# A change to a kernel

A Trainium2 kernel in Tile. Each change is traced through the code before it is run; then its result is given, and at the end why.

## The inputs

From the reference program:

~~~python
D_MODEL = 1024
BATCH = 1
SEQ = 256
DEPTH = 1
DEC_BATCH = 8
DEC_SEQ = 4
PAST_LEN = 2048
PAGE_SIZE = 128
D_CONV = D_MODEL // 2
CONV_WIDTH = 31
D_SSM = D_MODEL // 2
SSM_GROUP = 16
SSM_GROUPS = D_SSM // SSM_GROUP
SSM_STATE = 64
N_EXPERTS = 32
TOP_K = 4
D_FF = D_MODEL
SWIGLU_LIMIT = 7.0
SWIGLU_ALPHA = 1.702
DT_MIN = 1e-3
DT_MAX = 1e-1
LN_EPS = 1e-5
DN_ALPHA = (2 * DEPTH) ** 0.25
DN_BETA = (8 * DEPTH) ** -0.25
IN_COLS = 2 * D_CONV + D_SSM + 2 * D_MODEL
kernel_name = "gated_conv_s5_moe_decoder_step"
_first_inputs = setup_inputs
_narrow_inputs = setup_inputs
~~~

The reference program's inputs, by name, type and shape:

~~~text
x_prompt: float32 [1, 256, 1024]
x_sample: float32 [8, 4, 1024]
state_conv: float32 [1, 8, 30, 512]
state_ssm_re: float32 [1, 8, 32, 64]
state_ssm_im: float32 [1, 8, 32, 64]
c_prompt: float32 [1, 1024]
c_sample: float32 [8, 1024]
w_ada: float32 [1, 1024, 6144]
b_ada: float32 [1, 6144]
w_in: float32 [1, 1024, 3584]
b_in: float32 [1, 3584]
w_dw: float32 [1, 31, 512]
b_dw: float32 [1, 512]
conv_ln_g: float32 [1, 512]
conv_ln_b: float32 [1, 512]
w_pw: float32 [1, 512, 1024]
b_pw: float32 [1, 1024]
lam_re: float32 [1, 32, 64]
lam_im: float32 [1, 32, 64]
log_dt: float32 [1, 32]
b_re: float32 [1, 32, 64, 16]
b_im: float32 [1, 32, 64, 16]
c_re: float32 [1, 32, 16, 64]
c_im: float32 [1, 32, 16, 64]
d_skip: float32 [1, 32, 16]
w_sv: float32 [1, 512, 1024]
b_sv: float32 [1, 1024]
w_sg: float32 [1, 512, 1024]
b_sg: float32 [1, 1024]
w_out: float32 [1, 1024, 1024]
b_out: float32 [1, 1024]
ln1_g: float32 [1, 1024]
ln1_b: float32 [1, 1024]
w_router: float32 [1, 1024, 32]
b_router: float32 [1, 32]
w1: float32 [1, 32, 1024, 2048]
b1: float32 [1, 32, 2048]
w2: float32 [1, 32, 1024, 1024]
b2: float32 [1, 32, 1024]
ln2_g: float32 [1, 1024]
ln2_b: float32 [1, 1024]
~~~

## The kernel

This version passes the check below. Parts that the changes do not touch are left out, as marked.

~~~python
import concourse.bass as bass
from concourse import mybir
F32 = mybir.dt.float32
I32 = mybir.dt.int32
U32 = mybir.dt.uint32
BF16 = mybir.dt.bfloat16
F32R = mybir.dt.float32r
AF = mybir.ActivationFunctionType
ALU = mybir.AluOpType
PSUM = bass.MemoryType.PSUM
P = 128
LEAD, KEEP = 2, 4
ON = {"B00": "V", "B01": "V", "B20": "V", "B21": "V", "B31": "V", "C10": "V", "C11": "V", "C20": "V", "C21": "V", "C30":
      "V", "C31": "V", "C40": "V", "C41": "V", "H2": "G", "L11": "V", "M0": "G", "M1": "G", "M2": "G", "R00": "V", "R01": "G",
      "R11": "G", "R21": "G", "R31": "G", "T00": "V", "T01": "A", "T02": "V", "T03": "A", "T10": "V", "T11": "A", "T20": "V",
      "T21": "A", "T30": "V", "T32": "V", "U01": "A", "U02": "V", "U03": "V", "U11": "A", "U12": "V", "U22": "V", "U23": "V",
      "U30": "G", "U32": "V", "W0": "V", "W2": "V", "W4": "V", "a0": "G", "a2": "G", "b01": "V", "b02": "V", "b03": "V", "b11":
      "V", "b20": "V", "b21": "V", "b22": "V", "b23": "V", "b30": "G", "b32": "G", "b33": "V", "g2": "G", "l2": "G", "l5": "G",
      "l6": "G", "m5": "V", "m7": "V", "n31": "G", "n33": "G", "n51": "G", "o0": "V", "o2": "V", "o3": "V", "o6": "V", "o7": "V",
      "p2": "G", "p6": "G", "pw4": "V", "q10": "G", "q11": "G", "q12": "G", "q15": "G", "q2": "G", "q5": "G", "q9": "G", "s1":
      "G", "sg2": "G", "sv0": "G", "x0": "V", "x1": "V", "x2": "V", "x3": "V", "y00": "A", "y10": "A", "y12": "A", "y21": "V",
      "y22": "A", "y31": "V", "z0": "V", "z1": "V", "z2": "V", "z3": "V", "z4": "V", "z6": "V"}
ORDER = """C3 w0 C2 C0 W0 C1 s0 s1 w1 W1 s2 w2 W2 s3 U0 g0 U1 U3 U2 w3 m t C4 a0 D3 W3 S0 r m D1 S1 S2 L0 D1 R0 L1 R1 m m g1 R2 a1 T m
# ... lines 24 to 27 left out
MED = {"hh0": 0, "mg0": 0, "hh1": 1, "mg1": 1, "cb": 2, "mgh0": 2, "cs": 3, "mgh1": 3, "bb": 4, "H0": 4, "ge": 4, "sq": 4,
       "vh": 4, "xsq0": 4, "H1": 5, "yh": 5, "xa0": 5, "zs": 6, "rs": 6, "xa1": 6, "U": 7, "sv2": 7,
       "xsq1": 7, "b1m": 2, "v": 8, "hm0": 8, "scr": 7, "r4": 9, "yx": 9, "hm1": 9}
SBUF = 212 * 1024 - 4352
MAGIC = 12582912.0
TWO_PI = 6.283185
ALPHA = 2.0 ** 0.25
EPS = 1e-5
ENG = mybir.EngineType
NE = 32
NB = 9
TAIL = 0
NONE = 512
class Mem:
    def __init__(self, nc, size):
        nc.alloc_sbuf_tensor("sbuf", (P, size // 4), F32, side="right")
        self.nc, self.base, self.size, self.n = nc, nc.sbuf_top, size, 0
    def at(self, off, shape, dt, name):
        self.n += 1
        return self.nc.alloc_sbuf_tensor_at(f"{name}.{self.n}", list(shape), dt, offset=self.base + off)[:]
class Region:
    def __init__(self, mem, lo, hi):
        self.mem, self.lo, self.hi, self.tags = mem, lo, hi, {}
    def take(self, size):
        o = self.lo
        self.lo += -(-size // 32) * 32
        assert self.lo <= self.hi, (self.lo, self.hi)
        return o
    def reserve(self, tag, size, bufs=1):
        if tag not in self.tags:
            self.tags[tag] = [self.take(size) for _ in range(bufs)]
        return self.tags[tag]
    def tile(self, shape, dt, name, tag=None, bufs=1):
        size = 2 if dt == BF16 else 4
        for n in shape[1:]:
            size *= n
        o = self.reserve(tag or name, size, bufs)
        o.append(o.pop(0))
        return self.mem.at(o[-1], shape, dt, name)
class Slots:
    def __init__(self, mem, offs, words):
        self.mem, self.ready, self.words, self.held = mem, list(offs), words, {}
    def get(self, name, at=0):
        assert self.ready and name not in self.held, (name, list(self.held))
        self.held[name] = self.ready.pop(self.ready.index(at) if at else 0)
        return self.view(name, name)
    def view(self, name, new, lo=0, n=None):
        return self.mem.at(self.held[name] + 4 * lo, (P, n or self.words), F32, new)
    def free(self, *names):
        self.ready += [self.held.pop(n) for n in names]
def front(tc, A, O, cst, wr, mo, ms, fp, pm, hp, hl, h2, h2d, cm, posm, cnt, modd, rsc, b1h):
# ... lines 79 to 82 left out
    def psum(name, bufs=4, tag="mm"):
        return pm.tile([P, 512], F32, tag=tag, bufs=bufs, name=name)
    def tr(name):
        return psum(name, 3, "tr")
    def small(shape, name, dt=F32, r=fp):
        return r.tile(shape, dt, name)
    o = fp.take(2240)
    early, late = (Region(fp.mem, o, o + 2240) for _ in range(2))
    def med(name, shape=(4, 288), low=None):
        n = 1
        for d in shape:
            n *= d
        t = (ms.view(name, low) if low else ms.get(name, mo[MED[name]]))[:, 0:n]
        if len(shape) == 2:
            return t.rearrange("p (a b) -> p a b", a=shape[0])
        return t.rearrange("p (a b c) -> p a b c", a=shape[0], b=shape[1])
    def part(name, new, i, n):
        return ms.view(name, f"{new}{i}", 288 * n * i, 288 * n).rearrange("p (a b) -> p a b", a=n)
    def h512(name):
        return fp.tile([P, 512], F32, tag="sg", bufs=2, name=name)
    def split(x, hi, lo, e=nc.vector):
        nc.scalar.copy(hi.bitcast(F32R), x)
        e.tensor_tensor(lo.bitcast(F32R), x, hi, op=ALU.subtract)
    def on(key, least="V"):
        return {"V": V, "G": g, "A": nc.scalar}[ON.get(key, least)]
    def cp(key, out, in_, least="A"):
        e = on(key, least)
        (e.copy if e is nc.scalar else e.tensor_copy)(out, in_)
    def wsplit(name, x, half, k, e):
        hi = fp.tile([P, 1024], F32, tag="hi", bufs=3, name=f"{name}h{half}")
        lo = wr.view(name, f"{name}l{half}", 1024 * half, 1024)
        split(x[:, 1024 * half:1024 * half + 1024], hi, lo, e)
        return [y.rearrange("p (k n) -> p k n", k=k) for y in (hi, lo)]
    def mm3(out, w, x, ks=None, late=False):
        n = len(w)
        for k in ks or range(n):
            (wh, wl), (xh, xl) = ([a.bitcast(F32R) for a in p] for p in (w[k], x[k]))
            nc.tensor.matmul(out, wh, xh, start=k == 0, stop=False)
            nc.tensor.matmul(out, wh, xl, start=False, stop=False)
            if not late:
                nc.tensor.matmul(out, wl, xh, start=False, stop=k == n - 1)
        for k in range(n) if late else ():
            nc.tensor.matmul(out, w[k][1].bitcast(F32R), x[k][0].bitcast(F32R), start=False, stop=k == n - 1)
    def tp(out, in_):
        n = in_.shape[0]
        nc.tensor.transpose(out, in_, ident[0:n, 0:n])
    q = nc.scalar
    g = nc.gpsimd
    V = nc.vector
# ... lines 132 to 135 left out
    def load_ada0(k):
        wada.append(slot(f"wada0_{k}"))
        nc.sync.dma_start(wada[k], A["w_ada"][0, k * P:(k + 1) * P, 0:2048])
# ... lines 139 to 159 left out
    def vcol(n, j):
        return vt[:, off[n] + j:off[n] + j + 1]
    def vcols(n, k=8):
        return vt[:, off[n]:off[n] + k]
# ... lines 164 to 170 left out
    def mod_k(ps, k, w):
        for c in range(4):
            nc.tensor.matmul(ps[32 * c:32 * c + 32, :], cT[:, k, :], w[:, c * 512:c * 512 + 512],
                             start=k == 0, stop=k == 7, tile_position=(0, 32 * c))
    def mod_end(gi, m):
        pt = tr(f"tm{gi}")
        for i in range(4):
            tp(pt[:, i * P:i * P + P], m[:, i * P:i * P + P])
        o = small([P, 16, 9], f"md{gi}")
        tt(o.rearrange("p (c i) s -> p c i s", c=4), pt.rearrange("p (i c s) -> p c i s", i=4, c=4)[:, :, :, 0:9],
           vt[:, 16 * gi:16 * gi + 16].rearrange("p (c i) -> p c i", c=4).unsqueeze(3).to_broadcast([P, 4, 4, 9]), op=ALU.add)
        return o
# ... lines 183 to 199 left out
    def frac(x, tmp):
        V.tensor_scalar(tmp, x, MAGIC, None, op0=ALU.add)
        V.tensor_scalar(tmp, tmp, MAGIC, None, op0=ALU.subtract)
        tt(x, x, tmp, op=ALU.subtract)
# ... lines 204 to 237 left out
    def bc16(x):
        return x.unsqueeze(2).to_broadcast([P, 16, 16])
# ... lines 240 to 245 left out
    Q = [slot("Qre").rearrange("p (a s c) -> p a s c", a=16, s=4),
# ... lines 247 to 257 left out
    G = ((slice(0, 64), slice(0, 16)), (slice(64, 128), slice(16, 32)))
# ... lines 259 to 280 left out
    H = [med(f"H{i}", (16, 73)) for i in range(2)]
# ... lines 282 to 284 left out
    W = [slot(f"W{i}").rearrange("p (a q) -> p a q", a=16) for i in range(2)]
    def w_tr(n, ps):
        i, j = n // 4, n % 4
        for a in range(4):
            tp(ps[:, a * P:a * P + P], Q[i][:, 4 * j + a].rearrange("p s c -> p (s c)"))
        return n, ps
    def w_out(n, ps):
        i, j = n // 4, n % 4
        cp(f"W{n}", W[i][:, 4 * j:4 * j + 4], ps.rearrange("p (a q) -> p a q", a=4))
# ... lines 294 to 315 left out
    def weights():
        for nm in ORDER:
# ... lines 318 to 323 left out
            elif s == "q":
                yield nm, "w_in", 6 + j // 2, j % 2, 8
            elif s == "o" and j % 2 == 0:
                for n in ("sg", "sv"):
                    yield f"{n}{j}", f"w_{n}", j // 4, j // 2 % 2, 4
            elif s == "p" and j in (0, 2, 4, 6):
                yield f"pw{j}", "w_pw", j // 4, j // 2 % 2, 4
        for j in range(8):
            yield f"o{j}", "w_out", j // 2, j % 2, 8
    loads, nw, seen, md_n = [], 0, set(), 0
    for nm in ORDER:
        if nm == "m" and md_n % 9 < 8:
            loads.append((nw, 1, "w_ada", 8 + md_n // 9 * 8 + md_n % 9))
        md_n += nm == "m"
# ... lines 338 to 340 left out
    for i, (nm, n, b, *_) in enumerate(halves):
        if (n, b) not in seen:
            seen.add((n, b))
            loads.append((i - LEAD, 0, n, b))
# ... lines 345 to 347 left out
    def pump(n=None, b=None):
        while loads and (len(wr.ready) > KEEP or n and (n, b) not in loaded):
            m, i = loads.pop(0)
            t = loaded[m, i] = slot(f"{m}{i}")
            nc.sync.dma_start(t, A[m][i] if m != "w_ada" else A[m][0, i % 8 * P:(i % 8 + 1) * P, i // 8 * 2048:(i // 8 + 1) * 2048])
        return loaded.get((n, b))
    ws, todo, half = {}, iter(halves), {}
    def ahead(n=1):
        for _ in range(n):
            x = next(todo, None)
            if x:
                nm, n_, b, h, k = x
                ws[nm] = wsplit(f"{n_}{b}", pump(n_, b), h, k, on(nm, "G" if nm[0] in "po" else "V")) + [f"{n_}{b}"]
    def used(j):
        n = ws.pop(j)[2]
        half[n] = half.get(n, 0) + 1
        if half[n] == 2:
            wr.free(n)
# ... lines 366 to 369 left out
    for k in range(10):
        if k < 8:
# ... lines 372 to 375 left out
            else:
                e.tensor_scalar(x, x, md0[:, 8 + k, 0:1], md0[:, k, 0:1], op0=ALU.mult, op1=ALU.add)
        if k % 2 and k > 2:
            n = (k - 3) // 2
            split(hp[n], hh[n // 2][:, n % 2 * 2:n % 2 * 2 + 2], hl[n], on(f"M{n}"))
# ... lines 381 to 396 left out
    def proj(nm, x=hx, ps=None, ks=None):
        ps = ps or psum(f"z{nm}")
        h, l, _ = ws[nm]
        mm3(ps[:, 0:288], [(h[:, k], l[:, k]) for k in range(8)], x, ks, nm == "s0")
        if not ks or 7 in ks:
            used(nm)
        return ps[:, 0:288]
    ahead(3)
    cb = med("cb", (4, 286))
    cs = med("cs", (4, 8, 34))
# ... lines 407 to 412 left out
    U = med("U", (16, 72))
    X = {}
    def st_s(j):
        ps = proj(f"s{j}")
        nc.scalar.activation(zs[:, j], ps, AF.Identity, bias=vcol("b_in", 8 + j))
        ahead()
    def st_w(n):
        X[f"w{n}"] = [w_tr(i, tr(f"tW{i}")) for i in (2 * n, 2 * n + 1)]
    def st_W(n):
        for x in X[f"w{n}"]:
            w_out(*x)
        if n == 3:
            wr.free("Qre", "Qim")
    def st_C(k):
        make_cl(k)
        if k == 4:
            wr.free("pb")
            ms.free("s4a", "s4b")
    def st_U(r):
        for s in range(4):
            o = U.rearrange("p (j r) n -> p r j n", r=4)[32 * s:32 * s + 32, r]
            i_ = zs.rearrange("p j (n s) -> p s j n", s=4)[32 * r:32 * r + 32, s]
            cp(f"U{r}{s}", o, i_, "G" if s % 2 else "A")
    def st_g(j):
        pg = proj(f"g{j}")
        X["sg"] = h512(f"sgl{j}")[:, 0:288]
        nc.scalar.activation(X["sg"], pg, AF.Sigmoid, bias=vcol("b_in", 4 + j))
        ahead()
    def st_a(j):
        pa, sg = proj(f"a{j}"), X["sg"]
        V.scalar_tensor_tensor(cb[:, j, 30:286], pa[:, 0:256], vcol("b_in", j), sg[:, 0:256], op0=ALU.add, op1=ALU.mult)
        V.scalar_tensor_tensor(cs[:, j, :, 30:34], pa[:, 256:288].rearrange("p (s i) -> p s i", i=4), vcol("b_in", j),
                               sg[:, 256:288].rearrange("p (s i) -> p s i", i=4), op0=ALU.add, op1=ALU.mult)
        ahead()
    def st_e(_):
        g.dma_start(O["conv_s"], cs[:, :, :, 4:34])
        g.dma_start(O["conv_p"], cb[:, :, 256:286])
    v = []
    def vt_(j):
        if not v:
            v.append(med("v"))
        return v[0][:, j, 0:256] if isinstance(j, int) else v[0][:, j, 0:256]
    def conv2(j):
        V.tensor_scalar(vt_(j), cb[:, j, 0:256], wd[:, 0, j:j + 1], vcol("b_dw", j), op0=ALU.mult, op1=ALU.add)
        yield
        for k in range(1, 31):
            V.scalar_tensor_tensor(vt_(j), cb[:, j, k:k + 256], wd[:, k, j:j + 1], vt_(j), op0=ALU.mult, op1=ALU.add)
            yield
    def conv1(j, n):
        for k in range(31):
            t = fp.tile([P, n, 256], F32, tag="tap", bufs=2, name=f"tap{k}") if k else vt_(slice(j, j + n))
            for i in range(n):
                nc.scalar.activation(t[:, i], cb[:, j + i, k:k + 256], AF.Identity, scale=wd[:, k, j + i:j + i + 1],
                                     bias=0.0 if k else vcol("b_dw", j + i))
            if k:
                g.tensor_tensor(vt_(slice(j, j + n)), vt_(slice(j, j + n)), t, op=ALU.add)
            yield
    taps = {"D": (x for j in range(2) for x in conv2(j)), "A": conv1(2, 2)}
    def st_D(n):
        for _ in range(n):
            next(taps["D"], None)
    def st_A(n):
        for _ in range(n):
            next(taps["A"], None)
    vs = small([P, 4, 8, 4], "vs")
    def st_x(i):
        w = X[f"x{i}"] = slot(f"win{i}")
        t = w[:, 0:992].rearrange("p (s i k) -> p s i k", s=8, i=4)
        c = cs[:, i]
        c = bass.AP(tensor=c.tensor, offset=c.offset, ap=[c.ap[0], [34, 8], [1, 4], [1, 31]])
        w = wd[:, :, i].unsqueeze(1).unsqueeze(1).to_broadcast([P, 8, 4, 31])
        on(f"x{i}", "G").tensor_tensor(t, c, w, op=ALU.mult)
    def st_X(i):
        t = X[f"x{i}"][:, 0:992].rearrange("p (s i k) -> p s i k", s=8, i=4)
        V.tensor_reduce(vs[:, i], t, axis=mybir.AxisListType.X, op=ALU.add)
        wr.free(f"win{i}")
    gts = {}
    def gt(j):
        j = (j + 8) % 16
        if j // 6 not in gts:
            gts[j // 6] = slot(f"gt{j // 6}")
        return gts[j // 6][:, (j % 6) * 288:(j % 6) * 288 + 288]
    def st_q(j):
        ps = proj(f"q{j}")
        nc.scalar.activation(gt(j), ps, AF.Sigmoid, bias=vcol("b_in", 12 + j))
        ahead()
        X["gates"] = X.get("gates", 0) + 1
        if X["gates"] == 16:
            ms.free("hh0", "hh1")
    def st_m(_):
        next(steps)
    ssm = small([P, 2, 16, 8], "ssm")
    def st_S(n):
# ... lines 506 to 511 left out
        S = []
        for i in range(2):
            ps = psum(f"S{a0}_{i}")
            for a in range(na):
                nc.tensor.matmul(ps[:, a * 72:a * 72 + 72], W[i][:, a0 + a], U[:, a0 + a], start=True, stop=True)
            S.append(ps[:, 0:na * 72].rearrange("p (a n) -> p a n", a=na))
        sl = slice(a0, a0 + na)
# ... lines 519 to 526 left out
    def scan(i):
        wro = X["wro"]
        V.tensor_tensor_scan(wro[:, i * 1024:i * 1024 + 1024], X["r4"], wro[:, i * 1024:i * 1024 + 1024], 0.0, op0=ALU.mult, op1=ALU.add)
    after = (slice(1, 64), slice(0, 63)), (slice(72, 73), slice(63, 64))
    def st_r(_):
        X["r4"] = med("r4", (16, 64)).rearrange("p a n -> p (a n)")
        r4v = X["r4"].rearrange("p (a n) -> p a n", a=16)
        nc.scalar.copy(r4v, mag[:, 3].unsqueeze(2).to_broadcast([P, 16, 64]))
        g.memset(r4v[:, :, 0:1], 0.0)
# ... lines 536 to 572 left out
    def st_L(i):
        clt.append(slot(f"CL{i}").rearrange("p (a k c) -> p a k c", k=4, a=16))
        g.memset(clt[i], 0.0)
        for n, (rr, cc) in enumerate(G):
            cp(f"L{i}{n}", clt[i][rr, :, :, cc], cld[i][rr])
        if i:
            wr.free("CLd")
    def st_t(_):
        X["T"] = slot("T").rearrange("p (a q) -> p a q", a=16)
        g.memset(X["T"], 0.0)
        X["dg"] = h512("dg")[0:32].rearrange("p (a c) -> p a c", a=16)
        tt(X["dg"], ident[0:32, 0:32].unsqueeze(1).to_broadcast([32, 16, 32]), dsk.unsqueeze(2).to_broadcast([32, 16, 32]), op=ALU.mult)
    def st_T(_):
        ps, T, dg = psum("T"), X["T"], X["dg"]
        pv = ps.rearrange("p (j q) -> p j q", j=4)
        for j in range(4):
            for n in range(5):
                for r in range(4):
# ... lines 591 to 594 left out
                    elif n == 2:
                        nc.tensor.matmul(o[:, 0:32], ident[0:32, 0:32], dg[:, a], start=False, stop=True, **pos)
                    else:
                        nc.tensor.matmul(o[:, 32:P], bq[:, n - 3, a], clt[n - 3][:, a, 0:3].rearrange("p k c -> p (k c)"),
# ... lines 599 to 603 left out
    def st_y(r):
# ... lines 605 to 607 left out
        for j in range(4):
            a = 4 * j + r
            nc.tensor.matmul(ps[:, j], X["T"][:, a], U[:, a], start=True, stop=False)
            for i in range(2):
                nc.tensor.matmul(ps[:, j], clt[i][:, a].rearrange("p k c -> p (k c)"), H[i][:, a, 0:72], start=False, stop=i == 1)
# ... lines 613 to 637 left out
    def proj4(nm, j, x):
        h, l, _ = ws[f"{nm}{j - j % 2}"]
        c = slice(j % 2 * P, j % 2 * P + P)
        ps = psum(f"{nm}{j}")
        mm3(ps[:, 0:288], [(h[:, k, c], l[:, k, c]) for k in range(4)], x)
        if j % 2:
            used(f"{nm}{j - 1}")
            ahead()
        return ps[:, 0:288]
    def mg(j):
        return X["mg"][j][:, 0]
# ... lines 649 to 652 left out
    def st_M(_):
        g1c, a2, b2 = md[1][:, 0:8], md[2][:, 0:8], md[1][:, 8:16]
        X.update(g1c=g1c, a2=a2, b2=b2)
        g.tensor_tensor(gb, g1c, vcols("b_out").unsqueeze(2).to_broadcast(b9), op=ALU.mult)
        g.tensor_scalar(a2, a2, 1.0, None, op0=ALU.add)
        g.tensor_tensor(t9, a2, vcols("ln1_b").unsqueeze(2).to_broadcast(b9), op=ALU.mult)
        g.tensor_tensor(b2, b2, t9, op=ALU.add)
        g.tensor_tensor(a2, a2, vcols("ln1_g").unsqueeze(2).to_broadcast(b9), op=ALU.mult)
        g.tensor_scalar(lga[:, 0:8], vcols("ln1_g"), ALPHA, None, op0=ALU.mult)
        g.tensor_scalar(lga[:, 8:16], vcols("ln1_b"), ALPHA, None, op0=ALU.mult)
    def b84(x, h):
        return x[:, 4 * h:4 * h + 4, 1:9].unsqueeze(3).to_broadcast([P, 4, 8, 4])
    def smp(x):
        return x[:, :, 256:288].rearrange("p j (s i) -> p j s i", i=4)
# ... lines 667 to 681 left out
    def st_E(_):
        st_D(100)
        st_A(100)
        fp.tags["hi"].insert(0, min(fp.tags["tap"]))
        ms.free("cb", "cs")
        X["on512"] = small([P, P], "on512", r=late2)
        g.memset(X["on512"], 1.0 / 512.0)
        g.tensor_tensor(v[0][:, :, 256:288].rearrange("p j (s i) -> p j s i", i=4), vs,
                        vcols("b_dw", 4).unsqueeze(2).unsqueeze(3).to_broadcast([P, 4, 8, 4]), op=ALU.add)
# ... lines 691 to 704 left out
    M = (P, P, 32)
    lgt = small([P, 3, 32], "lgt", r=late)
    lgb = small([P, 3, 32], "lgb", r=late)
    def st_i(_):
        wrt = X["wrt"] = small([P, 8, 32], "wrt", r=late2)
        q.dma_start(wrt, A["w_router"][0].rearrange("(k p) e -> p k e", p=P))
        X["brt"] = small([P, 32], "brt", r=late)
        q.dma_start(X["brt"], A["b_router"].to_broadcast([P, 32]))
        X["tri"] = small([P, P], "tri", r=late2)
        q.dma_start(X["tri"], A["params"][:, 480:608])
    def st_I(_):
# ... lines 716 to 723 left out
        X["h2b"] = fp.tile([P, 2, 1024], F32, "h2b", "tab")
# ... lines 725 to 727 left out
    def st_h(i):
        m = M[i + 1]
        for h in range(2):
            ps = psum(f"h2b{i}_{h}")
            for k in range(4):
                nc.tensor.matmul(ps[0:m, k * P:k * P + P], X["bb"][i][:, 4 * h + k], ident, start=True, stop=True)
            nc.scalar.copy(X["h2b"][0:m, i, 512 * h:512 * h + 512], ps[0:m])
        ps = psum(f"lgb{i}")
        for k in range(8):
            nc.tensor.matmul(ps[0:m, 0:32], X["bb"][i][:, k], X["wrt"][:, k], start=k == 0, stop=k == 7)
        for t in (2,) if i else (0, 1):
            tt(lgb[0:m, t], ps[0:m, 0:32], X["brt"][0:m], op=ALU.add)
# ... lines 740 to 777 left out
    def st_k(_):
        ps = tr("g2")
        tp(ps[0:72, 0:P], md[2][:, 8:16].rearrange("p c s -> p (c s)"))
        g2 = h512("g2")[0:72, 0:P]
        nc.scalar.copy(g2, ps[0:72, 0:P])
        nc.sync.dma_start(modd.rearrange("s (c p) -> c s p", c=8), g2)
# ... lines 784 to 814 left out
    def mean_mm(j):
        nc.tensor.matmul(pmu[:, 0:288], on1k, xa[j // 4][:, j % 4], start=j == 0, stop=j == 7)
# ... lines 817 to 820 left out
    for j in range(8):
        ps = first[j][:, 0:288] if j < 3 else proj(f"o{j}", mp)
        ahead()
        xj = xa[j // 4][:, j % 4]
        V.scalar_tensor_tensor(xj[:, 0:256], ps[:, 0:256], g1c[:, j, 0:1], xj[:, 0:256], op0=ALU.mult, op1=ALU.add)
        ts = late.tile([P, 8, 4], F32, tag="ts", bufs=2, name=f"ts{j}")
# ... lines 827 to 839 left out
    def quads(ps, w, x, h, cols):
        for i in range(4):
            nc.tensor.matmul(ps[32 * i:32 * i + 32, cols], w[i], x[h][:, i, cols], start=h == 0, stop=h == 1, tile_position=(0, 32 * i))
# ... lines 843 to 858 left out
    for i, r in enumerate((cst["pm32"][:, 0:1], cst["pm32"])):
        for t in range(3):
            nc.tensor.matmul(ps[0:M[t], 96 + t:97 + t] if i == 0 else ps[0:M[t], 32 * t:32 * t + 32], ev[i][:, t * P:t * P + M[t]], r,
                             start=True, stop=True)
    nc.scalar.activation(rsc[:, 0:2], ps[:, 96:98], AF.Sqrt, bias=cst["eps"])
    nc.scalar.activation(rsc[0:32, 2:3], ps[0:32, 98:99], AF.Sqrt, bias=cst["eps"][0:32])
# ... lines 865 to 873 left out
    def to_rows(t, h):
        ps, m = psum(f"th{t}_{h}"), M[t]
        for i in range(4):
            tp(ps[0:m, i * P:i * P + P], hm[h][:, i, t * P:t * P + m])
        c = slice(512 * h, 512 * h + 512)
        V.scalar_tensor_tensor(h2[0:m, t, c], ps[0:m], rsc[0:m, t:t + 1], h2b[0:m, t // 2, c], op0=ALU.mult, op1=ALU.add)
# ... lines 880 to 896 left out
    to_rows(0, 1)
    nc.tensor.matmul(ps, tri, msk, start=True, stop=False)
    nc.tensor.matmul(ps[:, 1:3], ones[:, 0:1].to_broadcast([P, P]), msk[:, 0:1].to_broadcast([P, 2, 32]), start=False, stop=False)
    nc.tensor.matmul(ps[:, 2], ones[:, 0:1].to_broadcast([P, P]), msk[:, 1], start=False, stop=True)
    V.tensor_copy(cnt[32:33], ps[32:33, 2])
    V.scalar_tensor_tensor(posm, ps, 1.0, msk, op0=ALU.add, op1=ALU.mult)
# ... lines 903 to 920 left out
def moe(tc, sb, wring, pm, ident, iotaj, h2, h2d, h2off, cm, posm, cnt, b1s3, sel, place, acc, accs, w1, w2, tail, pre, ln_rows, first, final):
# ... lines 922 to 924 left out
    def at_(o, shape, name):
        return sb.mem.at(o, shape, F32, name)
    def bank(tag, name):
        return pm.tile([P, 512], F32, tag=tag, bufs=1, name=name)
    o_ac, o_g1, o_sg, o_ht, o_yp, o_y1, o_g, o_gst, o_ac2, o_atx, o_tab = (
        place[n] for n in ("acts", "g1", "sg", "ht", "ysp", "y1", "G", "gst", "acts2", "atx", "tab"))
    acts = [at_(o + 1024 * j, [P, 256], f"acts{2 * i + j}") for i, o in enumerate((o_ac, o_ac2, o_ac2 + 2048)) for j in range(2)]
    ats = [at_(o + 1024 * j, [P, 256], f"at{2 * i + j}") for i, o in enumerate((o_sg, o_atx)) for j in range(2)]
    gs, gsx = (at_(h2off + 4096 * i, [P, 1024], f"gs{i}") for i in range(2))
    ht, htx = at_(o_ht, [P, 8, P], "ht"), at_(h2off + 8192, [P, 8, P], "htx")
    tabs = [(t[:, 0:2], t[:, 2:3].bitcast(U32)) for t in (at_(o_tab + 32 * i, [P, 3], f"tab{i}") for i in range(5))]
    ysp = at_(o_yp, [P, 1024], "ysp")
    ysx = at_(o_y1, [P, 1024], "ysx")
    wt = {}
    b1v = b1s3.rearrange("p (u c n) -> p u c n", u=2, c=4)
    todo = [(e, i) for e in range(NE) for i in range(12)]
    at = (NE - 1) * 12 + TAIL
    todo[at:at] = [(NE, i) for i in range(len(tail))]
    def load(n):
        for e, i in todo[:n]:
            t = wring.get(f"w_{e}_{i}").rearrange("p (h d) -> p h d", h=2)
            if e == NE:
                tail[i](t)
            elif i < 8:
                nc.sync.dma_start(t.rearrange("p h d -> p (h d)"), w1[e, i * P:(i + 1) * P, :])
            else:
                nc.sync.dma_start(t, w2[e, (i - 8) * 2 * P:(i - 7) * 2 * P, :].rearrange("(h p) d -> p h d", p=P))
            wt.setdefault(e, []).append(t)
        del todo[:n]
    def done(e, ks):
        wring.free(*(f"w_{e}_{k}" for k in ks))
        load(len(ks))
    def onehot(e, lo=None, o=o_g):
        s = at_(o, [P, 3, P], f"S_{e}_{lo}")
        if lo is None:
            o, bc = s.rearrange("p t (n s) -> p t n s", n=2), [P, 3, 2, 64]
            i, x = iotaj[:, 0:64].unsqueeze(1).unsqueeze(2), posm[:, :, e:e + 2].unsqueeze(3)
        else:
            o, bc = s, [P, 3, P]
            i, x = iotaj[:, lo:lo + P].unsqueeze(1), posm[:, :, e:e + 1]
        nc.vector.tensor_tensor(o, i.to_broadcast(bc), x.to_broadcast(bc), op=ALU.is_equal)
        return s
    def lists(e, s, tab, pair):
        nm, n = f"_{e}_{pair}", 4 if pair else 2
        (tf, ti), ps = tab, pm.tile([P, 512], F32, tag="m", bufs=2, name=f"li_{e}_{pair}")
        for t in range(3):
            nc.tensor.matmul(ps[:, 0:n], s[:, t], cm[:, t].rearrange("p e c -> p (e c)")[:, 2 * e:2 * e + n], start=t == 0, stop=t == 2)
        nc.vector.tensor_scalar(tf[:, 0:1], ps[:, 1:2], float(NONE), None, op0=ALU.add)
        nc.vector.tensor_copy(ti, tf[:, 0:1])
        for i in range(2) if pair else ():
            nc.vector.tensor_copy(tf[64 * i:64 * i + 64, 1:2], ps[64 * i:64 * i + 64, 2 * i:2 * i + 1])
        if not pair:
            nc.vector.tensor_copy(tf[:, 1:2], ps[:, 0:1])
    def fetch(g, tab):
        nc.gpsimd.indirect_dma_start(out=g, out_offset=None, in_=h2d, in_offset=bass.IndirectOffsetOnAxis(ap=tab[1], axis=0),
                                     bounds_check=287, oob_is_err=False)
    def columns(nm, gs=gs):
        for h in range(2):
            tp = pm.tile([P, 4, P], F32, tag="m", bufs=2, name=f"gt{nm}_{h}")
            for i in range(4):
                nc.tensor.transpose(tp[:, i], gs[:, P * (4 * h + i):P * (4 * h + i) + P], ident)
            (nc.vector.tensor_copy if h else nc.scalar.copy)(ht[:, 4 * h:4 * h + 4], tp)
    def columns_x(nm, m):
        r = slice(64 * m, 64 * m + 64)
        tp = pm.tile([P, 8, 64], F32, tag="m", bufs=2, name=f"gt{nm}")
        for k in range(8):
            nc.tensor.transpose(tp[:, k], gsx[r, P * k:P * k + P], ident[r, r])
        nc.scalar.copy(htx[:, :, r], tp)
    def silu(nm, a, g, m=0):
        g1 = at_(o_g1 + 1024 * m, [P, 256], f"g1{nm}")
        nc.vector.tensor_scalar_min(g1, g[:, 0:256], 7.0)
        sg = at_(o_sg + 1024 * m, [P, 256], f"sg{nm}")
        nc.scalar.activation(sg, g1, AF.Sigmoid, scale=1.702)
        nc.vector.tensor_scalar(a, g[:, 256:512], -7.0, 7.0, op0=ALU.max, op1=ALU.min)
        nc.vector.scalar_tensor_tensor(a, a, 1.0, g1, op0=ALU.add, op1=ALU.mult)
        nc.vector.tensor_tensor(a, a, sg, op=ALU.mult)
    def ff1_mm(e, h, w, outs, fill={}):
        for c, (o, tp) in enumerate(outs):
            nc.tensor.matmul(o, sel[0:96, e:e + 1].to_broadcast([96, w]), b1v[0:96, :, c, :], start=True, stop=False, tile_position=tp)
        for k in range(8):
            if k in fill:
                fill[k]()
            wk = wt[e][k].rearrange("p u (c n) -> p c u n", c=4)
            for c, (o, tp) in enumerate(outs):
                nc.tensor.matmul(o, h[:, k], wk[:, c], start=False, stop=k == 7, tile_position=tp)
    def ff1(e, b, fill={}):
        gu = bank("ABC"[b and 1 + b % 2], f"gu_{e}_{b}")
        outs = [(gu[32 * c:32 * c + 32, :].rearrange("p (u n) -> p u n", u=2), (0, 32 * c)) for c in range(4)]
        h = htx[:, :, 32 * b - 64:32 * b - 32] if b > 1 else ht[:, :, 64 * (e % 2) + 32 * b:64 * (e % 2) + 32 * b + 32]
        ff1_mm(e, h, 32, outs, fill)
        silu(f"_{e}_{b}", acts[b], gu, b % 2)
    def act_tr(nm, bs, tag="D"):
        tp = bank(tag, f"at{nm}")
        for m, (a, t) in enumerate(bs):
            for h in range(2):
                o = 256 * m + 128 * h
                nc.tensor.transpose(tp[:, o:o + P], a[:, h * P:h * P + P], ident)
        for m, (a, t) in enumerate(bs):
            nc.scalar.copy(t, tp[:, 256 * m:256 * m + 256])
    def ff2(e, b, ys, r, fill={}):
        y = bank("CBA"[b and 1 + b % 2], f"y_{e}_{b}")
        at = ats[b if b < 2 else 2 + b % 2]
        for kt in range(8):
            if kt in fill:
                fill[kt]()
            c, h = kt // 2, kt % 2
            for q in range(4):
                nc.tensor.matmul(y[32 * q:32 * q + 32, 0:256], at[:, h * P + 32 * c:h * P + 32 * c + 32],
                                 wt[e][8 + c][:, h, 256 * q:256 * q + 256], start=kt == 0, stop=kt == 7, tile_position=(0, 32 * q))
        for q in range(4):
            i, s = slice(32 * q, 32 * q + 32), slice(256 * q, 256 * q + 256)
            if e + 1 == NE and b < 2:
                nc.vector.tensor_tensor(wt[NE][0][r:r + 32, 0, s], y[i, 0:256], wt[NE][1][i, 0, s], op=ALU.mult)
            (nc.vector.tensor_copy if q % 2 and b else nc.scalar.copy)(ys[r:r + 32, s], y[i, 0:256])
    def gates(o, nm, tab):
        g = at_(o, [P, 288], f"gst{nm}")
        nc.vector.tensor_scalar(g, iotaj[:, 0:288], tab[0][:, 0:1], tab[0][:, 1:2], op0=ALU.is_equal, op1=ALU.mult)
        return g
    def scatter(nm, gst, ys, gated=False):
        for t in range(2):
            for n in range(2):
                sc = pm.tile([P, 512], F32, tag="sc", bufs=2, name=f"sc{nm}_{t}_{n}")
                nc.tensor.matmul(sc, gst[:, t * P:t * P + P], ys[:, n * 512:n * 512 + 512], start=True, stop=True)
                a = acc[:, t, n * 512:n * 512 + 512]
                if gated:
                    u = at_(o_g1, [P, 512], f"u{nm}_{t}_{n}")
                    nc.vector.tensor_tensor(u, sc, wt[NE][1][:, 0, n * 512:n * 512 + 512], op=ALU.mult)
                    sc = u
                nc.vector.tensor_tensor(a, a, sc, op=ALU.add)
        ss = pm.tile([P, 512], F32, tag="sc", bufs=2, name=f"ss{nm}")
        for c in range(4):
            nc.tensor.matmul(ss[32 * c:32 * c + 32, 0:256], gst[:, 256:288], ys[:, c * 256:c * 256 + 256],
                             start=True, stop=True, tile_position=(0, 32 * c))
        ss = ss[:, 0:256]
        if gated:
            u = at_(o_atx, [P, 256], f"us{nm}")
            nc.vector.tensor_tensor(u, ss, wt[NE][1][:, 1, 256:512], op=ALU.mult)
            ss = u
        nc.vector.tensor_tensor(accs, accs, ss, op=ALU.add)
    def more(e, reg):
        nm, tab = f"_{e}_m", tabs[4]
        lists(e, onehot(e, 192), tab, 0)
        fetch(gsx, tab)
        def part(m):
            columns_x(f"{nm}{m}", m)
            gu = [bank("BC"[i], f"gu{nm}{m}_{i}") for i in range(2)]
            ff1_mm(e, htx[:, :, 64 * m:64 * m + 64], 64,
                   [(gu[c // 2][64 * (c % 2):64 * (c % 2) + 64, :].rearrange("p (u n) -> p u n", u=2), (0, 64 * (c % 2))) for c in range(4)])
            for i in range(2):
                silu(f"{nm}{m}_{i}", ats[2 + i], gu[i], i)
            act_tr(f"{nm}{m}", list(zip(ats[2:], ats[:2])))
            y = bank("B", f"y{nm}{m}")
            for kt in range(8):
                c, h = kt // 2, kt % 2
                for q in range(2):
                    nc.tensor.matmul(y[64 * q:64 * q + 64, :], ats[c // 2][:, h * P + 64 * (c % 2):h * P + 64 * (c % 2) + 64],
                                     wt[e][8 + c][:, h, 512 * q:512 * q + 512], start=kt == 0, stop=kt == 7, tile_position=(0, 64 * q))
            for q in range(2):
                nc.scalar.copy(ysx[64 * m:64 * m + 64, 512 * q:512 * q + 512], y[64 * q:64 * q + 64, :])
        part(0)
        with tc.If(reg > 256):
            part(1)
        scatter(nm, gates(o_atx, nm, tab), ysx, e + 1 == NE)
    def hint(e, reg, half, b):
        tc.mark_branch_hint_location(f"{half}{e}_{b}", hint=reg > 32 * b, engines=engs)
    def tokens(e):
        reg = nc.values_load(cnt[32:33, e:e + 1], engines=with_pool, min_val=0, max_val=288)
        hint(e, reg, "a", 1)
        return reg
    def rest(e, reg, half, f, b=1):
        with tc.If(reg > 32 * b, label=f"{half}{e}_{b}"):
            if b < 5:
                hint(e, reg, half, b + 1)
            end = f(b)
            if b < 5:
                rest(e, reg, half, f, b + 1)
            if end:
                end()
    def ph1(e, reg):
        def f(b):
            if b in (2, 4):
                columns_x(f"_{e}_{b}", b // 2 - 1)
            ff1(e, b)
            if b == 5:
                with tc.If(reg > 192):
                    more(e, reg)
        rest(e, reg, "a", f)
        hint(e, reg, "b", 1)
        ff1(e, 0, {5: lambda: act_tr(f"_{e}_1", list(zip(acts[1:3], ats[1:3])))})
    def ph2(e, reg):
        def first():
            ff2(e, 1, ysp, 64 * (e % 2) + 32)
        def f(b):
            fill = {}
            if b < 5:
                fill[4] = lambda: act_tr(f"_{e}_{b + 1}", [(acts[b + 1], ats[2 + (b + 1) % 2])])
            ff2(e, b, ysx, 32 * b - 64, fill)
        with tc.If(reg > 32, label=f"b{e}_1"):
            hint(e, reg, "b", 2)
            with tc.If(reg > 64, label=f"b{e}_2") as two:
                hint(e, reg, "b", 3)
                nm = f"_{e}_x"
                gst = gates(o_g, nm, tabs[2 + e % 2])
                f(2)
                rest(e, reg, "b", f, 3)
                first()
                scatter(nm, gst, ysx, e + 1 >= NE)
            with two.Else():
                first()
        return None if e + 1 == NE else tokens(e + 1)
    steps = pre()
    load(len(wring.ready))
    def step(n=1):
        for _ in range(n):
            if "xa" in wring.held and next(steps, 0) == 0:
                load(1)
    with tc.manual_schedule(engines={ENG.PE, ENG.DVE, ENG.Activation, ENG.Pool}):
        s, sx = onehot(0, o=o_sg), onehot(0, 64)
        reg = tokens(0)
        for h in range(2):
            g = pm.tile([P, 512], F32, tag="m", bufs=2, name=f"ga{h}")
            for t in range(3):
                nc.tensor.matmul(g, s[:, t], h2[:, t, 512 * h:512 * h + 512], start=t == 0, stop=t == 2)
            (nc.vector.tensor_copy if h else nc.scalar.copy)(acc[:, 0, 512 * h:512 * h + 512], g)
        columns("_0", acc[:, 0])
        lists(0, s, tabs[0], 1)
        lists(0, sx, tabs[2], 0)
        for t in (accs, ysp[0:64], ysx, *acts[1:], acc, gsx, gs):
            nc.gpsimd.memset(t, 0.0)
        fetch(gsx, tabs[2])
        for e in range(NE):
            last, j = e + 1 == NE, e // 2
            if not last:
                s = onehot(e + 1, 64)
            ph1(e, reg)
            done(e, range(8))
            if e % 2 == 0 and e:
                scatter(f"_{e}", gst, ysp)
            if not last:
                lists(e + 1, s, tabs[2 + (e + 1) % 2], 0)
                fetch(gsx, tabs[2 + (e + 1) % 2])
            reg = ph2(e, reg)
            if e:
                step()
            if e == 1 or e and e % 2 == 0:
                gst = gates(o_gst, f"_{e}", tabs[j % 2])
            if e % 2 == 0 and e + 2 < NE:
                lists(e + 2, onehot(e + 2), tabs[(j + 1) % 2], 1)
                fetch(gs, tabs[(j + 1) % 2])
            if e == NE - 2:
                x, g = wt[NE]
                for t in range(2):
                    nc.gpsimd.tensor_tensor(acc[:, t], acc[:, t], g[:, 0], op=ALU.mult)
                    nc.gpsimd.tensor_tensor(acc[:, t], acc[:, t], x[:, t], op=ALU.add)
                nc.gpsimd.tensor_tensor(accs, accs, g[:, 1, 256:512], op=ALU.mult)
                nc.gpsimd.tensor_tensor(accs, accs, g[:, 1, 0:256], op=ALU.add)
            if last:
                nc.gpsimd.tensor_tensor(wt[NE][0][0:64, 0], ysp[0:64], wt[NE][1][0:64, 0], op=ALU.mult)
                ln_rows()
            act_tr(f"_{e}", [(acts[0], ats[0])])
            if last:
                nc.scalar.activation(at_(o_g, [P, 1], "sqrt"), ident[:, 0:1], AF.Sqrt)
                p1 = first("")
            elif e % 2:
                columns(f"_{e + 1}")
            ff2(e, 0, ysp, 64 * (e % 2))
            done(e, range(8, 12))
            if last:
                final("", p1, gst, wt[NE][0][:, 0], ysp, wt[NE][1])
            if e == 0:
                step(3)
                nc.gpsimd.memset(ysp[64:128], 0.0)
def kernel_body(tc, A, O, ring):
    nc = tc.nc
    mem = Mem(nc, SBUF)
    cp = Region(mem, 0, 33 * 1024 + 512)
    with tc.tile_pool(name="dram", bufs=1, space=bass.MemoryType.DRAM) as dr:
        cc = cp.tile([P, 480], F32, name="consts")
        nc.scalar.dma_start(cc, A["params"][:, 0:480])
        ones = cp.tile([P, 4], F32, name="ones")
        nc.vector.memset(ones, 1.0)
        eps = cp.tile([P, 1], F32, name="eps")
        nc.vector.memset(eps, EPS)
        cst = {"ident": cc[:, 0:128], "iota": cc[:, 128:448], "pm32": cc[:, 448:480], "ones": ones, "eps": eps, "lga": cp.tile([P, 16], F32, name="lga")}
        o = cp.take(12288)
        hp, hl = ([mem.at(o + 2304 * i, [P, 2, 288], F32, f"{n}{i}") for i in range(4)] for n in ("hp", "hl"))
        h2off = o
        h2 = mem.at(h2off, [P, 3, 1024], F32, "h2")
        cm = cp.tile([P, 3, 32, 2], F32, name="cm")
        comb = cm[:, :, :, 0]
        posm = cp.tile([P, 3, 32], F32, name="posm")
        cnt = cp.tile([P, 32], I32, name="cnt")
        sel = cp.tile([P, 32], BF16, name="sel")
        nc.vector.tensor_copy(sel, cc[:, 448:480])
        rsc = cp.tile([P, 3], F32, name="rsc")
        b1h = cp.tile([P, 2048], BF16, name="b1h")
        h2d = dr.tile([288, 1024], F32, name="h2d")
        modd = dr.tile([9, 1024], F32, name="modd")
        x1d = dr.tile([256, 1024], F32, name="x1d")
        xsd = dr.tile([P, 256], F32, name="xsd")
        wr = Slots(mem, [cp.take(0) + 8192 * i for i in range(ring)], 2048)
        o = cp.lo + 8192 * ring
        fp, sb = Region(mem, o, SBUF), Region(mem, o, SBUF)
        mo = [fp.take(4672) for _ in range(4)]
        fp.reserve("hi", 4096, 3)
        fp.reserve("tap", 2048, 2)
        m6 = [fp.take(4672) for _ in range(6)]
        mo += [m6[i] for i in (0, 4, 5, 1, 2, 3)]
        fp.reserve("tab", 8192)
        ms = Slots(mem, mo, 1168)
        with tc.tile_pool(name="fps", bufs=1, space=PSUM) as pm:
            with tc.manual_schedule(engines={ENG.PE, ENG.DVE, ENG.Activation, ENG.Pool}):
                xa, lga = front(tc, A, O, cst, wr, mo, ms, fp, pm, hp, hl, h2, h2d, cm, posm, cnt, modd, rsc, b1h)
        with tc.tile_pool(name="mps", bufs=1, space=PSUM) as pm:
            place = {}
            def put(end, **sizes):
                for n, size in sizes.items():
                    place[n] = sb.take(size)
                assert sb.lo <= end, (sb.lo, end)
                sb.lo = end
            wr.ready += [sb.take(8192) for _ in range((m6[4] - sb.lo) // 8192)]
            put(m6[4], acts=2048, accs=1024, G=1536)
            wr.ready.append(sb.take(8192))
            wr.get("xa", m6[4])
            put(m6[5] + 4672, gst=1152)
            put(SBUF, acts2=4096, atx=2048, acc=8192, ysp=4096, y1=4096, g1=2048, ht=4096, sg=2048, tab=160)
            acc = mem.at(place["acc"], [P, 2, 1024], F32, "acc")
            accs = mem.at(place["accs"], [P, 256], F32, "accs")
            b2s = mem.at(place["ysp"], [96, 1024], F32, "b2")[64:96]
            nc.gpsimd.dma_start(b2s, A["b2"][0])
            ident = cst["ident"]
            def pre():
                ps = pm.tile([P, 512], F32, tag="m", bufs=2, name="cbt")
                for t in range(3):
                    nc.tensor.transpose(ps[0:32, t * P:t * P + P], comb[:, t, :], ident)
                cbt = mem.at(place["sg"], [96, 288], F32, "cbts")[64:96]
                nc.scalar.copy(cbt, ps[0:32, 0:288])
                for t in range(2):
                    for n in range(2):
                        ps = pm.tile([P, 512], F32, tag="sc", bufs=2, name=f"b2_{t}_{n}")
                        nc.tensor.matmul(ps, cbt[:, t * P:t * P + P], b2s[:, n * 512:n * 512 + 512], start=True, stop=True)
                        a = acc[:, t, n * 512:n * 512 + 512]
                        nc.vector.tensor_tensor(a, a, ps, op=ALU.add)
                ps = pm.tile([P, 512], F32, tag="sc", bufs=2, name="b2_s")
                for c in range(4):
                    nc.tensor.matmul(ps[32 * c:32 * c + 32, 0:256], cbt[:, 256:288], b2s[:, c * 256:c * 256 + 256],
                                     start=True, stop=True, tile_position=(64, 32 * c))
                nc.vector.tensor_tensor(accs, accs, ps[:, 0:256], op=ALU.add)
                yield
                ps = pm.tile([P, 512], F32, tag="sc", bufs=2, name="rsb")
                dg = mem.at(place["G"], [P, 3, P], F32, "dg")
                for t in range(3):
                    m = P if t < 2 else 32
                    nc.vector.tensor_scalar(dg[0:m, t, 0:m], ident[0:m, 0:m], rsc[0:m, t:t + 1], None, op0=ALU.mult)
                    nc.tensor.matmul(ps[:, t * P:t * P + m], ones[0:m, 0:1].to_broadcast([m, P]), dg[0:m, t, 0:m], start=True, stop=True)
                for j in range(8):
                    x = xa[j // 4][:, j % 4]
                    nc.vector.tensor_tensor(x, x, ps[:, 0:288], op=ALU.mult)
                    nc.gpsimd.tensor_scalar(x, x, lga[:, j:j + 1], lga[:, 8 + j:9 + j], op0=ALU.mult, op1=ALU.add)
                yield
                ys = mem.at(place["acts2"], [P, 1024], F32, "x1s")
                for t in range(2):
                    for h in range(2):
                        ps = pm.tile([P, 512], F32, tag="m", bufs=2, name=f"tx{t}_{h}")
                        for i in range(4):
                            nc.tensor.transpose(ps[:, i * P:i * P + P], xa[h][:, i, t * P:t * P + P], ident)
                        nc.scalar.copy(ys[:, 512 * h:512 * h + 512], ps)
                    nc.scalar.dma_start(x1d[t * P:t * P + P], ys)
                    if t:
                        break
                    ps = pm.tile([P, 512], F32, tag="m", bufs=2, name="txs")
                    xs = mem.at(place["G"], [P, 256], F32, "x1ss")
                    for j in range(8):
                        c, i = j // 2, j % 2
                        nc.tensor.matmul(ps[32 * c:32 * c + 32, i * P:i * P + P], xa[j // 4][:, j % 4, 256:288], ident,
                                         start=True, stop=True, tile_position=(0, 32 * c))
                    nc.scalar.copy(xs, ps[:, 0:256])
                    nc.scalar.dma_start(xsd, xs)
                    yield
                wr.free("xa")
            def tail_x(t):
                nc.sync.dma_start(t, x1d.rearrange("(t p) d -> p t d", t=2))
            def tail_g(t):
                nc.sync.dma_start(t[:, 0], modd[0:1, 0:1024].to_broadcast([P, 1024]))
                nc.sync.dma_start(t[:, 1, 0:256], xsd)
                for c in range(4):
                    n = slice(256 * c, 256 * c + 256)
                    nc.sync.dma_start(t[32 * c:32 * c + 32, 1, 256:512], modd[1:9, n].unsqueeze(1).to_broadcast([8, 4, 256]))
                    for i, w in enumerate(("ln2_g", "ln2_b")):
                        nc.sync.dma_start(t[32 * c:32 * c + 32, 1, 512 + 256 * i:768 + 256 * i], A[w][:, n].to_broadcast([32, 256]))
            lnt = mem.at(h2off, [P, 2, 1024], F32, "lnt")
            yp = O["y_prompt"].rearrange("b (t p) d -> p (b t) d", p=P)
            H = [slice(0, 512), slice(512, 1024)]
            def ln_rows():
                for i, n in enumerate(("ln2_g", "ln2_b")):
                    nc.sync.dma_start(lnt[:, i], A[n].to_broadcast([P, 1024]))
            def psum(name, tag):
                return pm.tile([P, 512], F32, tag=tag, bufs=1 + (len(tag) > 1), name=name)
            def first(nm):
                p1 = [psum(f"s1{h}{nm}", "AB"[h]) for h in range(2)]
                for h in range(2):
                    nc.tensor.matmul(p1[h], ident, acc[:, 1, H[h]], start=True, stop=False)
                return p1
            def final(nm, p1, gst, ysg, ys, g):
                V = nc.vector
                m4 = mem.at(place["G"], [P, 4, 32], F32, "m4")
                sts = [mem.at(place["y1"] + 64 * t, [P, 2, 6], F32, f"fst{t}") for t in range(2)]
                mvs = [mem.at(place["y1"] + 128 + 32 * t, [P, 4], F32, f"fmv{t}") for t in range(3)]
                sq = mem.at(place["y1"] + 256, [P, 16], F32, "fsq")
                u = mem.at(place["g1"], [P, 256], F32, "ul")
                def share(t, h, ps, first=True):
                    nc.tensor.matmul(ps, gst[:, t * P:t * P + P], ysg[:, H[h]], start=first, stop=True)
                def rstd(mv, var):
                    nc.scalar.activation(mv[:, 2:3], var, AF.Sqrt, bias=eps)
                    return lambda: V.reciprocal(mv[:, 2:3], mv[:, 2:3])
                def norm(out, s, mv, gg, bb):
                    V.scalar_tensor_tensor(out, s, mv[:, 0:1], gg, op0=ALU.subtract, op1=ALU.mult)
                    V.scalar_tensor_tensor(out, out, mv[:, 2:3], bb, op0=ALU.mult, op1=ALU.add)
                def norm_p(out, s, mv, gg, bb, first=True):
                    if first:
                        V.tensor_scalar(mv[:, 3:4], mv[:, 0:1], mv[:, 2:3], -1.0, op0=ALU.mult, op1=ALU.mult)
                    nc.scalar.activation(out, s, AF.Identity, bias=mv[:, 3:4], scale=mv[:, 2:3])
                    nc.gpsimd.tensor_tensor(out, out, gg, op=ALU.mult)
                    nc.gpsimd.tensor_tensor(out, out, bb, op=ALU.add)
                p0 = [psum(f"s0{h}{nm}", "sc") for h in range(2)]
                for h in range(2):
                    share(0, h, p0[h])
                ss = psum(f"ss{nm}", "D")
                for c in range(4):
                    nc.tensor.matmul(ss[32 * c:32 * c + 32, 0:256], gst[:, 256:288], ys[:, c * 256:c * 256 + 256],
                                     start=True, stop=True, tile_position=(0, 32 * c))
                for h in range(2):
                    share(1, h, p1[h], False)
                V.tensor_scalar(m4, cst["pm32"].unsqueeze(1).to_broadcast([P, 4, 32]), 0.25, None, op0=ALU.mult)
                m4 = m4.rearrange("p c n -> p (c n)")
                for h in range(2):
                    V.tensor_tensor(acc[:, 0, H[h]], acc[:, 0, H[h]], p0[h], op=ALU.add)
                    V.bn_stats(sts[0][:, h], acc[:, 0, H[h]])
                V.bn_aggr(mvs[0][:, 0:2], sts[0])
                r0 = rstd(mvs[0], mvs[0][:, 1:2])
                V.tensor_tensor(u, ss[:, 0:256], g[:, 1, 256:512], op=ALU.mult)
                r0()
                for h in range(2):
                    norm_p(acc[:, 0, H[h]], acc[:, 0, H[h]], mvs[0], lnt[:, 0, H[h]], lnt[:, 1, H[h]], h == 0)
                V.tensor_tensor(accs, accs, u, op=ALU.add)
                V.bn_stats(sq[:, 0:6], accs)
                V.bn_aggr(sq[:, 8:10], sq[:, 0:6])
                mm = psum(f"fm{nm}", "sc")
                nc.tensor.matmul(mm[:, 0:1], m4, sq[:, 8:9], start=True, stop=True)
                V.bn_stats(sts[1][:, 0], p1[0])
                mv = mvs[2]
# ... lines 1376 to 1381 left out
                mm = psum(f"fv{nm}", "sc")
                nc.tensor.matmul(mm[:, 0:1], m4, sq[:, 11:12], start=True, stop=True)
                r1()
                r2 = rstd(mv, mm[:, 0:1])
# ... lines 1386 to 1394 left out
_RAW = ['x_prompt', 'x_sample', 'w_ada', 'w_router', 'b_router',
        'w1', 'b1', 'w2', 'b2', 'ln2_g', 'ln2_b']
_OUT = [('y_prompt', (1, 256, 1024)), ('y_sample', (128, 256)), ('states', (128, 2, 16, 9)),
        ('conv_s', (128, 4, 8, 30)), ('conv_p', (128, 4, 30))]
_RING = 12
def _layout(I):
    import numpy as np
    f = np.float32
    def cols(v):
        return v.reshape(-1, 128).T
    def gp(v):
        return v.reshape(16, 128).T
# ... lines 1407 to 1410 left out
    parts = [np.eye(128), np.broadcast_to(np.arange(320), (128, 320)), np.tile(np.eye(32), (4, 1)),
             np.triu(np.ones((128, 128)), 1),
             c.T.reshape(8, 128, 9).transpose(1, 0, 2).reshape(128, 72),
             gp(I['lam_re'][0]), gp(I['lam_im'][0]), gp(np.repeat(I['log_dt'][0], 64)), np.tile(I['d_skip'][0].reshape(16, 32).T, (4, 1))]
# ... lines 1415 to 1422 left out
    L = {n: I[n] for n in _RAW}
# ... lines 1424 to 1431 left out
def _unlayout(R):
    import numpy as np
    st = R['states'].reshape(2, 64, 2, 16, 9).transpose(2, 4, 3, 0, 1).reshape(2, 9, 32, 64)
    cs = R['conv_s'].transpose(2, 3, 1, 0).reshape(1, 8, 30, 512)
    cp = R['conv_p'].transpose(2, 1, 0).reshape(1, 1, 30, 512)
    c = np.ascontiguousarray
    return (R['y_prompt'], c(R['y_sample'].reshape(4, 8, 4, 256).transpose(1, 2, 0, 3)).reshape(8, 4, 1024), c(cp), c(st[0:1, 0:1]), c(st[1:2, 0:1]), c(cs), c(st[0:1, 1:]), c(st[1:2, 1:]))
def kernel(**inputs):
# ... lines 1440 to 1445 left out
    for name, a in _layout({n: np.asarray(v) for n, v in inputs.items()}).items():
        arrays[f"in_{name}_dram"] = a
        A[name] = nc.dram_tensor(f"in_{name}_dram", a.shape, mybir.dt.from_np(a.dtype), kind="ExternalInput").ap()
    for name, shape in _OUT:
        O[name] = nc.dram_tensor(f"out_{name}_dram", shape, F32, kind="ExternalOutput").ap()
# ... lines 1451 to 1455 left out
~~~

## The check

Each version is built for the chip and then run in the instruction-level simulator with its race detector on. The run must end, and the outputs must be finite and agree with the reference within bounds. A version can fail by a data race, a semaphore race, a deadlock, NaN or inf, wrong values, a read of memory that it has not written, or a refusal by the build. The simulator fills memory that was never written with NaN and refuses most reads of bytes that still belong to an earlier tile. Tile gives a tile its slot at its first write; tiles of one tag take their slots in the order in which the code first writes them, while other ready work may be reordered; a deadlock over slots is found when the kernel is built.

## Change 1, to the kernel above

~~~diff
--- before.py
+++ after.py
@@ -1152,25 +1152,30 @@
         for t in (accs, ysp[0:64], ysx, *acts[1:], acc, gsx, gs):
             nc.gpsimd.memset(t, 0.0)
         fetch(gsx, tabs[2])
+        ahead, sp = True, onehot(2, o=o_g1)
         for e in range(NE):
             last, j = e + 1 == NE, e // 2
             if not last:
                 s = onehot(e + 1, 64)
+            if ahead:
+                lists(e + 2, sp, tabs[(j + 1) % 2], 1)
+                fetch(gs, tabs[(j + 1) % 2])
+            if not last:
+                lists(e + 1, s, tabs[2 + (e + 1) % 2], 0)
             ph1(e, reg)
             done(e, range(8))
             if e % 2 == 0 and e:
                 scatter(f"_{e}", gst, ysp)
             if not last:
-                lists(e + 1, s, tabs[2 + (e + 1) % 2], 0)
                 fetch(gsx, tabs[2 + (e + 1) % 2])
             reg = ph2(e, reg)
             if e:
                 step()
             if e == 1 or e and e % 2 == 0:
                 gst = gates(o_gst, f"_{e}", tabs[j % 2])
-            if e % 2 == 0 and e + 2 < NE:
-                lists(e + 2, onehot(e + 2), tabs[(j + 1) % 2], 1)
-                fetch(gs, tabs[(j + 1) % 2])
+            ahead = e % 2 and e + 3 < NE
+            if ahead:
+                sp = onehot(e + 3, o=o_g1)
             if e == NE - 2:
                 x, g = wt[NE]
                 for t in range(2):
~~~

### Trace

1. Hunks in order.
- Before the loop: `sp = onehot(2, o=o_g1)`, a new [P,3,128] fp32 tile of 1536 bytes at `o_g1`.
- Loop head: the pair `lists(e + 2, sp, tabs[(j + 1) % 2], 1)` and `fetch(gs, …)` move here. This touches PSUM tag "m", tabs[0..1] and `gs`.
- `lists(e + 1, s, tabs[2 + (e + 1) % 2], 0)` moves above `ph1`. Its `fetch(gsx, …)` stays below.
- Loop tail: the pair one-hot moves from `o_g` to `o_g1`, built on odd e for e+3.

2. Trips. `ahead` is True entering e=0, giving lists(2) into tabs[1]. At the end of e=0, `0 % 2` is falsy. At the end of e=1, sp=onehot(4), and e=2 (j=1) writes lists(4) into tabs[0]. At the end of e=27, sp=onehot(30), and e=28 (j=14) writes tabs[1]. At e=29, 32<32 is false. Pairs 2…30 are covered with the same table parity as before.

3. Space and operands. `g1=2048` holds the 1536 bytes. `onehot` is the same VectorE instruction on another SBUF address. PSUM tag "m" keeps `bufs=2`, and each `li_` tile is written and read inside one `lists` call before the next is taken. No slot cycle arises.

4. Does anything overwrite `sp` before `lists` reads it? The other writers of `o_g1` are `silu` (`g1`, in `ph1` and `more`) and the gated `u` of `scatter`.
- Prologue: after `onehot(2)` comes `s = onehot(1, 64)` at `o_g`, then `lists(2, sp)`.
- Odd e: after `sp` come `act_tr` (writes `ats[0]` at `o_sg`), `columns`, `ff2`, `done`, and then the next head.
- `step()` uses "sg", "G" and "acts2", and is called before `sp`.

`g1` is first written in `ph1`, after the three matmuls that read `sp`. `silu` writes `g1` in full before reading it. The one-hot is intact when read.

5. Is tabs[(j+1)%2] still needed when it is rewritten at the head of even e? At e=2 it is tabs[0], pair 0. Its `gates(o_gst, "_1", tabs[0])` ran at e=1. `scatter("_2", gst, ysp)` reads `gst`, not the table. At e=4 it is tabs[1], whose gates ran at e=2 and whose fetch ran at e=0. At e=2, `gates` reads tabs[1], which lists(4) leaves alone. At e=30, j=15 reads tabs[1] from e=28, which is pair 30.

6. Is `gs` overwritten before it is transposed? Pair 2 is fetched at the head of e=0, after `memset(gs)`, and read by `columns("_2")` at the end of e=1. Pair 4 is fetched at the head of e=2, after that read in program order. `columns` and `fetch(gs)` use the one tile `gs`, and Tile generates the waits for that pair. The last fetch is at e=28, read at e=29, before `lnt` reuses those bytes at e=31.

7. Single tables. `lists(e+1)` writes tabs[2+(e+1)%2]. For e=0 that is tabs[3], while `ph2(0)` reads tabs[2]. For e=1 it is tabs[2], last read by `gates` in `ph2(0)` and by the fetch in the prologue, both earlier in program order. `more` uses tabs[4]. `gsx` is still refetched only after `ph1`, so `columns_x` sees expert e's rows.

8. `s` at `o_g`. `s = onehot(e+1, 64)` is now read before `ph1`. Previously `more`'s `onehot(e, 192)`, also at `o_g`, could come between the write and the read, so this move removes an exposure. In the prologue, `sx` at `o_g` is read by `lists(0, sx, …)` before `onehot(1, 64)`. After `step(3)` at e=0 (`dg` in "G") and `step()` at e=1 (`xs` in "G", read by a DMA), the next write is `s` at the next head. For odd e this matches the old sequence. At even e the old pair one-hot at `o_g` is simply gone.

9. Is the first write to `o_g1` ordered after `front`'s use of those bytes? `sb` and `fp` overlay the same region. The old first write there was VectorE's `g1` in `ph1(0)`. The new one is also VectorE, a little earlier, after the prologue's reads of `posm` and `cm`. The aliasing tiles come from `alloc_sbuf_tensor_at`, and the kernel hands bytes between such names throughout (`ats` and `sg` at `o_sg`, PE reader then ScalarE writer). The PE read of `sp` followed by `g1` is the same kind of dependency. It also closes by data: `g1` waits on `gu` matmuls issued after the `lists` matmuls, and the Trainium skill ("PSUM — Partial Sum Buffer") states that matmuls complete in program order. The last users of these bytes in `front` lie in lines left out.

10. Waits removed with the old block. `scatter` and `ph2` no longer precede the pair `lists`, and neither shares bytes with tabs[0..1] or `gs`. `sp` follows `g1` readers (ScalarE sigmoid, VectorE) whose results `a` already fed later VectorE work.

11. Weighing. No index, value or space fault was found. The riskiest new access is `sp` sharing `o_g1` with `g1`. It is closed by `lists(e + 2, sp, …)` standing before `ph1(e, reg)`. A race with `front`'s leftover bytes remains possible but is not shown by the printed lines. The forecast is a pass.

Verdict before the run: it passes the check (chance of passing: 80 in 100).

### Result

The version passed the check. It also gave the right result on a Trainium2 chip.

## Why change 1 passed

A near version read memory that it had not written, or went out of bounds:

~~~text
RuntimeError: Attempt to read data for sbuf tensor ysx.369_2965 (id: 375) accessed memory that's potentially conflicting with
  - S_8_None.613_8897 (line 47, 
~~~

From that version to this one:

~~~diff
--- before.py
+++ after.py
@@ -1153,5 +1153,5 @@
             nc.gpsimd.memset(t, 0.0)
         fetch(gsx, tabs[2])
-        ahead, sp = True, onehot(2, o=o_y1)
+        ahead, sp = True, onehot(2, o=o_g1)
         for e in range(NE):
             last, j = e + 1 == NE, e // 2
@@ -1176,5 +1176,5 @@
             ahead = e % 2 and e + 3 < NE
             if ahead:
-                sp = onehot(e + 3, o=o_y1)
+                sp = onehot(e + 3, o=o_g1)
             if e == NE - 2:
                 x, g = wt[NE]
~~~

The risk lies in which bytes hold the new pair one-hot `sp` (1536 bytes per partition). The rule comes from the check and the message: most reads under one tile name are refused where another tile wrote those bytes last.

`onehot(e + 3, o=o_g1)` holds because every tile at that address (`g1` in `silu`, `u` in `scatter`, `ul` in `final`) is made anew and written whole before it is read. Also, `lists(e + 2, sp, …)` reads `sp` before `ph1` writes `g1`.

The near version put `sp` at `o_y1`, under `ysx`. `ysx` is one long-lived tile. `ff2` rewrites 32 rows per block, but `scatter(nm, gst, ysx, …)` reads all 128. In the passing kernel the prologue `memset`, and the absence of any other tile's write there before `final`, protect that read.

`S_8_None` is `onehot(8)`, built at the end of e=5. The refused read of `ysx` is likely the `scatter` under `reg > 64` at e=6 or e=7, over rows that `ff2` had not rewritten. `onehot(2, o=o_y1)` has the same exposure. On a chip those rows would likely meet zero gates and finite 0/1 values, so the harm is doubtful (not run).

The trace in hindsight. Step 4 decided it: `lists` reads `sp` before `ph1`, and "`silu` writes `g1` in full before reading it".

Step 8 is false in "`step()` at e=1 (`xs` in "G"…)". `pre` has three yields, and `xs` precedes the third, so `step(3)` at e=0 writes it; the step at e=1 runs t=1 and breaks. Step 4's "The other writers of `o_g1` are" omits `ul` in `final`, written at e=31, after the last read of `sp` at e=28. Step 7's "`gsx` is still refetched only after `ph1`" leaves out `more`, which fetches `gsx` inside `ph1`, though for the same expert e. None of these alters the outcome.

Step 9 rested on left-out lines of `front` and on Tile ordering aliased names; the race detector raised nothing there.

To carry over. When a change parks a temporary tile on another buffer's bytes, check both that the temporary is read before the next writer and that every later reader of those bytes first rewrites all it reads. For the reads that the check refuses, a buffer cleared once, then written in part and read whole, cannot host it between that clear and the last whole read, unless the buffer's own writes cover the temporary's bytes again before the next whole read.
